# A change to a kernel

A Trainium2 kernel in Tile. Each change is traced through the code before it is run; then its result is given, and at the end why.

## The inputs

From the reference program:

~~~python
D_MODEL = 1024
BATCH = 1
SEQ = 256
DEPTH = 1
HEAD_DIM = 64
ROT_DIM = HEAD_DIM // 4
ROPE_THETA = 500000.0
NORM_EPS = 1e-6
NSA_HEADS = 8
NSA_KV_GROUPS = 2
NSA_GROUP_SIZE = NSA_HEADS // NSA_KV_GROUPS
CMP_BLOCK = 32
CMP_STRIDE = 16
SEL_BLOCK = 64
SEL_TOPN = 16
WINDOW = 512
NSA_Q_CHUNK = 32
MOBA_HEADS = 8
MOBA_BLOCK = 256
MOBA_TOPK = 3
MOBA_Q_CHUNK = 16
D_FF = 4 * D_MODEL
NSA_WIDTH = NSA_HEADS * HEAD_DIM
KV_WIDTH = NSA_KV_GROUPS * HEAD_DIM
MOBA_WIDTH = MOBA_HEADS * HEAD_DIM
OFF_KV = NSA_WIDTH
OFF_GN = OFF_KV + 6 * KV_WIDTH
OFF_M = OFF_GN + 3 * NSA_HEADS
OFF_GM = OFF_M + 3 * MOBA_WIDTH
IN_WIDTH = OFF_GM + 2 * D_MODEL
kernel_name = "hybrid_nsa_moba_gated_block"
_drawn_inputs = setup_inputs
def setup_inputs(seed: int = 0) -> dict:
    key = jax.random.key(seed)
    ks = jax.random.split(key, 17)
    f32 = jnp.float32
    def nrm(k, shape, fan_in):
        return jax.random.normal(k, shape, f32) * (fan_in ** -0.5)
    def gain(k, shape):
        return 1.0 + 0.01 * jax.random.normal(k, shape, f32)
    L = DEPTH
    return {
        "x": jax.random.normal(ks[0], (BATCH, SEQ, D_MODEL), f32),
        "norm1_g": gain(ks[1], (L, D_MODEL)),
        "w_in": nrm(ks[2], (L, D_MODEL, IN_WIDTH), D_MODEL),
        "cmp_pe_k": 0.02 * jax.random.normal(ks[3], (L, CMP_BLOCK, HEAD_DIM), f32),
        "cmp_pe_v": 0.02 * jax.random.normal(ks[4], (L, CMP_BLOCK, HEAD_DIM), f32),
        "cmp_k_w1": nrm(ks[5], (L, CMP_BLOCK * HEAD_DIM, HEAD_DIM), CMP_BLOCK * HEAD_DIM),
        "cmp_k_w2": nrm(ks[6], (L, HEAD_DIM, HEAD_DIM), HEAD_DIM),
        "cmp_v_w1": nrm(ks[7], (L, CMP_BLOCK * HEAD_DIM, HEAD_DIM), CMP_BLOCK * HEAD_DIM),
        "cmp_v_w2": nrm(ks[8], (L, HEAD_DIM, HEAD_DIM), HEAD_DIM),
        "w_up_nsa": nrm(ks[9], (L, NSA_WIDTH, D_MODEL), NSA_WIDTH),
        "w_up_moba": nrm(ks[10], (L, MOBA_WIDTH, D_MODEL), MOBA_WIDTH),
        "w_out": nrm(ks[11], (L, D_MODEL, D_MODEL), D_MODEL),
        "norm2_g": gain(ks[12], (L, D_MODEL)),
        "w_ff1": nrm(ks[13], (L, D_MODEL, D_FF), D_MODEL),
        "w_ff2": nrm(ks[14], (L, D_FF, D_MODEL), D_FF),
        "norm_f_g": gain(ks[15], (D_MODEL,)),
    }
def setup_inputs(seed=0):
    import zlib
    import numpy as np
    out = dict(_drawn_inputs(seed))
    spreads = {}
    factors = {'norm1_g': 8.0, 'cmp_pe_k': 24.138, 'cmp_pe_v': 64.0, 'norm2_g': 32.715, 'norm_f_g': 32.15}
    for name, (base, spread) in spreads.items():
        noise = np.random.default_rng([zlib.crc32(name.encode()), seed]).standard_normal(out[name].shape)
        drawn = base * np.exp(spread * noise) if base else spread * noise
        out[name] = __import__('jax').numpy.asarray(drawn.astype(out[name].dtype))
    for name, factor in factors.items():
        out[name] = (out[name] * factor).astype(out[name].dtype)
    return out
~~~

## The kernel

This version passes the check below. Parts that the changes do not touch are left out, as marked.

~~~python
from contextlib import ExitStack
import concourse.bass as bass
import concourse.tile as tile
from concourse import mybir
from concourse._compat import with_exitstack
from concourse.masks import make_identity
F32 = mybir.dt.float32
F32R = mybir.dt.float32r
AF = mybir.ActivationFunctionType
ALU = mybir.AluOpType
AX = mybir.AxisListType.X
NEG = -3.0e38
NWARM = 14
EPS = 1e-6
NCMP = 15
NSEVEN = 14
CHUNKS = (
    [(s, i, n) for i in range(2) for s, n in (("kva", 1536), ("kvb", 1632))]
    + [(s, i, 2048) for s in ("q", "qm", "km", "vm") for i in range(2)]
    + [("gm", i, 2048) for i in range(8)]
    + [("upn", i, 2048) for i in range(2)]
    + [("upm", i, 2048) for i in range(2)]
# ... lines 23 to 27 left out
NCH = len(CHUNKS)
C_Q, C_QM, C_KM, C_VM, C_GM, C_UPN, C_UPM, C_WOUT, C_FF = (
    4, 6, 8, 10, 12, 20, 22, 24, 28)
K_MASK, K_COS, K_SIN, K_CMP, K_BDK, K_BDV, K_N = 0, 128, 160, 192, 222, 252, 380
S_PE, S_W2, S_N = 0, 32, 160
@with_exitstack
def hybrid_layer(ctx: ExitStack, tc: tile.TileContext, gxd, xr, w, w1c, small, const, gf, out):
    nc = tc.nc
    act, dve, pool, pe = nc.scalar, nc.vector, nc.gpsimd, nc.tensor
    PS = bass.MemoryType.PSUM
    wp = ctx.enter_context(tc.tile_pool(name="wp", bufs=3))
    cp = ctx.enter_context(tc.tile_pool(name="cp", bufs=1))
    ps = ctx.enter_context(tc.tile_pool(name="ps", bufs=1, space=PS))
    at_stack = ExitStack()
    ap_ = at_stack.enter_context(tc.tile_pool(name="att", bufs=1))
    early_stack = ExitStack()
    ps_e = early_stack.enter_context(tc.tile_pool(name="ps_e", bufs=1, space=PS))
    ctx.enter_context(tc.manual_schedule())
    def bank(tag, name):
        return ps.tile([128, 512], F32, name=name, tag=tag)
    turn = {"acc": ["acc0", "acc1"], "tp": ["tp", "yb"]}
    def next_bank(kind):
        t = turn[kind]
        t.append(t.pop(0))
        return bank(t[-1], kind)
    def acc_tile():
        return next_bank("acc")
    def tp_tile():
        return next_bank("tp")
    pools = {}
    def s_tile(x):
        if "s" not in pools:
            early_stack.close()
            pools["s"] = at_stack.enter_context(tc.tile_pool(name="ps_s", bufs=1, space=PS))
        return pools["s"].tile([128, 2, 512], F32, name="S" + "ab"[x])
    raw, hi, lo = {}, {}, {}
    def raw_tile(c):
        raw[c] = wp.tile([128, 2048], F32, name="raw", bufs=4)
    def load_part(c, i, parts, m=1, queue=nc.sync):
        sec, j, n = CHUNKS[c]
        a, b = i * n // parts, (i + m) * n // parts
        queue.dma_start(raw[c][:, a:b], w[sec][j, :, a:b])
    def load(n):
        if n < NCH:
            c = n ^ 1 if C_FF + 4 <= n < C_FF + 2 + 2 * NSEVEN else n
            raw_tile(c)
            load_part(c, 0, 1)
    def split(c, part, parts=2, which=""):
# ... lines 76 to 78 left out
        if c not in hi:
            hi[c] = wp.tile([128, 2048], F32R, name="whi")
            lo[c] = wp.tile([128, 2048], F32R, name="wlo")
        a, b = part * n // parts, (part + 1) * n // parts
        if which != "l":
            act.activation(hi[c][:, a:b], raw[c][:, a:b], AF.Copy)
        if which != "h":
            dve.tensor_tensor(lo[c][:, a:b], raw[c][:, a:b], hi[c][:, a:b].bitcast(F32),
                              op=ALU.subtract)
    ident = cp.tile([128, 128], F32, name="ident")
    mhalf = cp.tile([128, 4], F32, name="mhalf")
    ones = cp.tile([128, 2], F32, name="ones")
    sm = cp.tile([128, S_N], F32, name="sm")
    kc_ = cp.tile([128, K_N], F32, name="kc")
    kE = ap_.tile([128, 2, 16, 32], F32, name="kE")
    raw1 = ap_.tile([128, 64], F32, name="raw1")
    gsum = ap_.tile([128, 32], F32, name="gsum")
    bdk = ap_.tile([128, 32], F32, name="bdk")
    w1 = ap_.tile([128, 2, 16, 64], F32, name="w1", tag="w1")
    xsq = ap_.tile([128, 8, 256], F32, name="xsq", tag="early")
    gx = cp.tile([128, 16 + 2048], F32, name="gx")
    raw_tile(0)
    raw_tile(1)
    def x_part(a, b):
        c0, c1 = (16 + 256 * a if a else 0), 16 + 256 * b
        nc.sync.dma_start(gx[:, c0:c1], gxd[:, c0:c1])
# ... lines 105 to 123 left out
    one = nc.const_aps.tensor(1.0, [128, 160], F32)
    pe.matmul(warm[:, 0:160], one[:, 0:128], one, start=True, stop=True, skip_group_check=True)
    for _ in range(NWARM):
        pe.transpose(warm[:, 0:128], ident, ident)
    dve.tensor_reduce(gsum, ident.rearrange("p (g i) -> p i g", g=4), op=ALU.add, axis=AX)
    pool.memset(ones, 1.0)
    pool.memset(kE[:, :, :, 30:32], 0.0)
    pool.memset(bdk[:, 30:32], 0.0)
    xT = gx[:, 16:].rearrange("p (k q) -> p k q", k=8)
    load(3)
    load(4)
    load(5)
    nc.sync.dma_start(sm, small)
    nc.sync.dma_start(kc_, const)
    g1, g2 = gx[:, 0:8], gx[:, 8:16]
    pe_sb = sm[:, S_PE:S_PE + 32].rearrange("p (s l) -> p s l", s=2)
    w2 = sm[:, S_W2:S_W2 + 128]
    cmask = kc_[:, K_MASK:K_MASK + 128]
    cos = kc_[:, K_COS:K_COS + 32].rearrange("p (t d) -> p t d", t=2)
    sin = kc_[:, K_SIN:K_SIN + 32].rearrange("p (t d) -> p t d", t=2)
    cmpm = kc_[:, K_CMP:K_CMP + 30].rearrange("p (t i) -> p t i", t=2)
    def act_tiles(name):
        return [cp.tile([128, 2048 + e], F32R, name=name + n, tag="act" + n.upper())
                for n, e in (("h", 128), ("l", 16))]
    def act_views(tiles, o):
        return (a[:, o:o + 2048].rearrange("p (k q) -> p k q", k=8) for a in tiles)
    h_tiles = act_tiles("hT")
    hTh, hTl = act_views(h_tiles, 16)
    for kt in range(8):
        act.activation(hTh[:, kt, :], xT[:, kt, :], AF.Copy, scale=g1[:, kt:kt + 1])
        if kt == 0:
            hi[0] = wp.tile([128, 2048], F32R, name="whi")
            lo[0] = wp.tile([128, 2048], F32R, name="wlo")
            dve.tensor_copy(hi[0][:, 0:384], raw[0][:, 0:384])
            split(0, 0, 4, "l")
        dve.scalar_tensor_tensor(hTl[:, kt, :], xT[:, kt, :], g1[:, kt:kt + 1],
                                 hTh[:, kt, :].bitcast(F32), op0=ALU.mult, op1=ALU.subtract)
        if kt:
            split(kt // 4 * 2, kt % 4, 4)
        if kt < 4:
            split(1, kt, 4)
    stat = cp.tile([128, 8], F32, name="stat")
    rstd = cp.tile([128, 2], F32, name="rstd")
    rstd8 = cp.tile([128, 2], F32, name="rstd8")
    def row_squares(i):
        a = slice(2 * i, 2 * i + 2)
        act.activation(xsq[:, a], xT[:, a], AF.Square)
    def row_sums(a, b, n):
        dve.tensor_tensor(xsq[:, a:a + n], xsq[:, a:a + n], xsq[:, b:b + n], op=ALU.add)
    def row_norm():
        tp = tp_tile()
        for t in range(2):
            mm(tp[:, 2 * t:2 * t + 2], xsq[:, 0, t * 128:(t + 1) * 128], ones, True, True)
        dve.tensor_scalar(stat[:, 0:2], tp[:, 0:4:2], 1.0 / 1024, EPS, op0=ALU.mult, op1=ALU.add)
        pool.tensor_tensor(rstd, stat[:, 0:2], mhalf[:, 0:2], op=ALU.pow)
    ev = []
    def at(pos, f, *a):
        ev.append((pos, f, a))
    def run_slot(mms):
        n = len(mms)
        es = sorted(ev, key=lambda e: e[0])
        ev.clear()
        j = 0
# ... lines 187 to 194 left out
    def paired(v):
        return v.rearrange("p (a b) -> p b a", a=2)
    def tok(v, turned=False):
        return v.rearrange("p (m b a) -> p m a b" if turned else "p (m a b) -> p m a b",
                           a=2, b=128)
    def mm(o, l, r, start, stop):
        if len(r.shape) > len(o.shape):
            o = o.rearrange("p (b a) -> p b a", a=2)
        pe.matmul(o, l, r, start=start, stop=stop, skip_group_check=True)
    def mm3(o, lh, ll, rh, rl, first, last):
        return [lambda: mm(o, lh, rh, first, False),
                lambda: mm(o, lh, rl, False, False),
                lambda: mm(o, ll, rh, False, last)]
    def mm3_halves(o, lh, ll, rh, rl, first, last):
        r = mm3(o, lh, ll, rh, rl, first, last)[:int(first)]
        return r + [m for x in range(2)
                    for m in mm3(o[:, 256 * x:256 * x + 256], lh, ll,
                                 *(v[:, 128 * x:128 * x + 128] for v in (rh, rl)),
                                 first, last)[int(first):]]
    def xstat(c, n, accs, kts, ks=range(4), x=None, last=7):
        r = []
        xh, xl = x or (hTh, hTl)
        h, l = hi[c], lo[c]
        order = [(t, k) for t in range(2) for k in ks]
        if c < 6 or c == C_WOUT:
            order.sort(key=lambda e: e[1])
        for t, k in order:
            kt = kts[k]
            if True:
                lh, ll = (a[:, kt, t * 128:(t + 1) * 128] for a in (xh, xl))
                r += mm3(accs[t][:, :n], lh, ll, paired(h[:, k * n:(k + 1) * n]),
                         paired(l[:, k * n:(k + 1) * n]), kt == 0, kt == last)
        return r
    def wstat(o, c, off, nk, ncol, ah, al, ks=None, first=0, last=None):
        r = []
        last = nk - 1 if last is None else last
        for k in (range(nk) if ks is None else ks):
            a = k * ncol + off
            r += mm3(o, hi[c][:, a:a + 128], lo[c][:, a:a + 128], paired(ah[:, k, :]),
                     paired(al[:, k, :]), k == first, k == last)
        return r
    def split_events(c, hs, ls):
        for i in range(2):
            at(hs[i], split, c + 2, i, 2, "h")
        for i in range(2):
            if ls[i] <= 1:
                at(ls[i], split, c + 2, i, 2, "l")
        if ls[1] <= 1:
            at(max(ls) + 0.05, load, c + 6)
    def std_events(c):
        if c == C_QM + 1:
            split_events(c, (0.0, 0.51), (0.3, 0.52))
        elif c == C_VM + 1:
            split_events(c, (0.0, 0.06), (0.09, 0.6))
        elif 9 <= c < 20 and c % 2:
            split_events(c, (0.0, 0.07 if c == 13 else 0.06), (0.09, 0.46))
        elif 9 <= c < 20:
            split_events(c, (0.0, 0.45), (0.3, 0.8 if c > 10 else 0.92))
        else:
            split_events(c, (0.0, 0.45), (0.3, 0.46))
    kva = ap_.tile([128, 2, 128], F32, name="kva")
    kcd = ap_.tile([128, 2, 4, 2, 64], F32, name="kcd")
    kvb = ap_.tile([128, 2, 408], F32, name="kvb")
    vm = ap_.tile([128, 2, 512], F32, name="vm")
    tm = {"kva": kva, "kvb": kvb, "vm": vm}
    def evac_twice(t, acc):
        act.activation(kcd[:, t], acc[:, 0:256].rearrange("p (a d) -> p a d", a=4)[:, :, None, :]
                       .to_broadcast([128, 4, 2, 64]), AF.Copy, scale=rstd[:, t:t + 1])
    def q_scale():
        act.activation(rstd8, rstd, AF.Copy, scale=0.125)
        act.activation(stat[:, 4:6], rstd, AF.Copy, scale=0.5)
    def evac_tm(sec, t, acc, n):
        if sec == "kva":
            acc, n = acc[:, 256:384], 128
        r = rstd8 if sec in ("q", "qm") else rstd
        act.activation(tm[sec][:, t, :], acc[:, :n], AF.Copy, scale=r[:, t:t + 1])
    def rope(z, nh):
        v = z.rearrange("p t (h d) -> p t h d", d=64)
        b = lambda a: a[:, :, None, :].to_broadcast([128, 2, nh, a.shape[-1]])
        tb = ap_.tile([128, 2, 8, 16], F32, name="rope")[:, :, :nh, :]
        for o, i in ((0, 8), (8, 0)):
            dve.tensor_tensor(tb[:, :, :, o:o + 8], v[:, :, :, i:i + 8], b(sin[:, :, o:o + 8]),
                              op=ALU.mult)
        dve.tensor_tensor(v[:, :, :, 0:16], v[:, :, :, 0:16], b(cos), op=ALU.mult)
        dve.tensor_tensor(v[:, :, :, 0:16], v[:, :, :, 0:16], tb, op=ALU.add)
    def transp_heads(src, dst, *parts):
        turn_heads(src, *parts)
        turned_evac(dst, *parts)
    def turn_heads(src, *parts):
        tps = U["turned"] = [tp_tile() for _ in parts]
        for i, tp in zip(parts, tps):
            for j in range(2):
                for t in range(2):
                    pe.transpose(tp[:, j * 256 + t * 128:j * 256 + t * 128 + 128],
                                 src[:, t, (2 * i + j) * 128:(2 * i + j + 1) * 128], ident)
    def turned_evac(dst, *parts):
        for i, tp in zip(parts, U["turned"]):
            heads_evac(tp.rearrange("p (a q) -> p a q", a=2), dst, i)
    def heads_evac(v, dst, i):
        ps = slice(2 * i, 2 * i + 2)
        if not isinstance(dst, tuple):
            if i == 0:
                act.activation(dst[:, ps, :], v, AF.Copy)
            else:
                dve.tensor_copy(dst[:, ps, :], v)
            return
        split_evac(v, tuple(d[:, ps, :] for d in dst))
    def split_evac(v, dst):
        h, l = dst
        act.activation(h, v, AF.Copy)
        dve.tensor_tensor(l, v, h.bitcast(F32), op=ALU.subtract)
    def qk_tiles(name, n):
        return tuple(ap_.tile([128, n, 256], F32R, name=name + x) for x in "hl")
    def transp_k(src, dst):
        tp = tp_tile()
        for t in range(2):
            pe.transpose(tp[:, t * 128:(t + 1) * 128], src[:, t, :], ident)
        split_evac(tp[:, None, 0:256], dst)
    bdv = [ap_.tile([128, 4, 128], F32R, name="bdv" + x) for x in "hl"]
    bdv_sum = xsq[:, 0:2].rearrange("p a (g d) -> p (a g) d", d=128)
    gl = ap_.tile([128, 4, 30], F32, name="gl")
    gates = (ap_.tile([128, 56], F32, name="gates")[:, 0:48]
             .rearrange("p (b q t h) -> p b q t h", b=3, q=4, t=2))
    U = {}
    def cmp_gather():
        tps = [tp_tile() for _ in range(2)]
        for s, tp in enumerate(tps):
            for g in range(2):
                for t in range(2):
                    pe.transpose(tp[:, g * 256 + t * 128:g * 256 + t * 128 + 128],
                                 kcd[:, t, 2 * s + g].rearrange("p a d -> p (a d)"), ident)
            U["kc", s] = tp
    def gather_evac(s):
        tp = U["kc", s]
        for l2 in range(2):
            p0 = l2 * 64
            v = tp[p0:p0 + 64, l2:]
            v = bass.AP(tensor=v.tensor, offset=v.offset,
                        ap=[list(v.ap[0]), [256, 2], [2, 16], [16, 15]])
            o = kE[p0:p0 + 64, s, :, 0:30].rearrange("p l (g i) -> p g l i", g=2)
            dve.tensor_tensor(
                o, v, pe_sb[p0:p0 + 64, s, None, :, None].to_broadcast([64, 2, 16, 15]),
                op=ALU.add)
    def cmp_mlp1():
        tp = tp_tile()
        for l in range(16):
            for s in range(2):
                g = 64 * s + 32 * (l % 2)
                mm(tp[g:g + 32, 0:64], kE[:, s, l, :], w1[:, s, l, :], l < 2, l >= 14)
        act.activation(raw1, tp[:, 0:64], AF.Copy)
    def cmp_sum():
        tp = tp_tile()
        for s in range(2):
            r = slice(s * 64, (s + 1) * 64)
            mm(tp[r, 0:30], raw1[r, :], gsum[r, 0:30], True, True)
        act.activation(gl[:, 0], tp[:, 0:30], AF.Copy)
        dve.tensor_tensor(gl[:, 1], gl[:, 0], gl[:, 0], op=ALU.mult)
        dve.tensor_scalar(gl[:, 1], gl[:, 1], 0.044715, 1.0, op0=ALU.mult, op1=ALU.add)
        dve.tensor_tensor(gl[:, 1], gl[:, 1], gl[:, 0], op=ALU.mult)
        act.activation(gl[:, 2], gl[:, 1], AF.Tanh, scale=0.7978845608028654)
        dve.scalar_tensor_tensor(gl[:, 3], gl[:, 2], 1.0, gl[:, 0], op0=ALU.add, op1=ALU.mult)
    def cmp_mlp2():
        tk = tp_tile()
        mm(tk[:, 0:30], w2[0:64, :], gl[0:64, 3, :], True, True)
        groups = [slice(g * 32, g * 32 + 30) for g in range(4)]
        for r in groups:
            mm(tk[r, 128:256], gl[64:128, 3, :], w2[64:128, :], True, True)
        dve.tensor_tensor(bdk[:, 0:30], tk[:, 0:30], kc_[:, K_BDK:K_BDK + 30], op=ALU.mult)
        for g, r in enumerate(groups):
            dve.tensor_tensor(bdv_sum[r, g, :], tk[r, 128:256], kc_[r, K_BDV:K_BDV + 128],
                              op=ALU.mult)
    def bdv_high():
        act.activation(bdv[0], bdv_sum, AF.Copy)
    def bdv_low():
        dve.tensor_tensor(bdv[1], bdv_sum, bdv[0].bitcast(F32), op=ALU.subtract)
    def gate_evac():
        for t in range(2):
            g = kvb[:, t, 384:408].rearrange("p (b q h) -> p b q h", b=3, q=4)
            act.activation(gates[:, :, :, t, :], g, AF.Tanh, scale=0.5)
        f = gates.rearrange("p b q t h -> p (b q t h)")
        dve.tensor_scalar(f, f, 1.0, 0.5, op0=ALU.add, op1=ALU.mult)
    qT = ap_.tile([128, 4, 256], F32, name="qT", tag="qT")
    qrT, qmT, kmT = (qk_tiles(n, 4) for n in ("qr", "qm", "km"))
    kswT = qk_tiles("ksw", 2)
    pcs = ap_.tile([128, 2, 4, 32], F32, name="pcs")
    pool.memset(pcs[:, :, :, 30:32], 0.0)
    st4 = (ap_.tile([128, 112], F32, name="st4")[:, 0:64]
           .rearrange("p (a b h) -> p a b h", a=4, h=2))
    def cmp_scores():
        tp = ps_e.tile([128, 512], F32, name="kvbacc0")
        for p in range(4):
            mm(tp[32 * p:32 * p + 32, 0:256], bdk, qT[:, p, :], True, True)
        act.activation(kva.rearrange("p t d -> p (t d)"), tp[:, 0:256], AF.Copy)
    def cmp_softmax():
        tp = ps_e.tile([128, 512], F32, name="kvbacc1")
        for t in range(2):
            pe.transpose(tp[:, t * 128:(t + 1) * 128], kva[:, t, :], ident)
        s4 = tp[:, 0:256].rearrange("p (b x) -> p b x", x=32)[:, :, 0:30]
        s4 = s4.rearrange("p b (h i) -> p b h i", h=2)
        s = (pcs.rearrange("p t q x -> p (t q) x")[:, :, 0:30]
             .rearrange("p b (h i) -> p b h i", h=2))
        for t in range(2):
            b = slice(4 * t, 4 * t + 4)
            dve.tensor_tensor(s[:, b], s4[:, b],
                              cmpm[:, t, None, None, :].to_broadcast([128, 4, 2, NCMP]), op=ALU.add)
        each = lambda a: st4[:, a, :, :, None].to_broadcast([128, 8, 2, NCMP])
        dve.tensor_reduce(st4[:, 0], s, op=ALU.max, axis=AX)
        dve.tensor_scalar(st4[:, 0], st4[:, 0], -1.0e30, None, op0=ALU.max)
        dve.tensor_tensor(s, s, each(0), op=ALU.subtract)
        act.activation(s, s, AF.Exp)
        dve.tensor_reduce(st4[:, 1], s, op=ALU.add, axis=AX)
        dve.tensor_scalar(st4[:, 1], st4[:, 1], 1.0e-30, None, op0=ALU.max)
        dve.reciprocal(st4[:, 2], st4[:, 1])
        a, b = (st4[:, i].rearrange("p (t q) h -> p t q h", t=2) for i in (3, 2))
        dve.tensor_tensor(a, b, gates[:, 0].rearrange("p q t h -> p t q h"), op=ALU.mult)
        dve.tensor_tensor(s, s, each(3), op=ALU.mult)
    def cmp_probs_t():
        tp = tp_tile()
        for t in range(2):
            pe.transpose(tp[:, t * 128:(t + 1) * 128],
                         pcs[:, t].rearrange("p q x -> p (q x)"), ident)
        U["pcT"] = ap_.tile([128, 4, 256], F32R, name="pcT", tag="qT")[:, 0:2]
        split_evac(tp[:, 0:256], (U["pcT"][:, 0], U["pcT"][:, 1]))
    yTh, yTl = {}, {}
    def y_tiles(m, **kw):
        for y, x in ((yTh, "h"), (yTl, "l")):
            y[m] = ap_.tile([128, 4, 256], F32R, name=f"yT{x}{m}", **kw)
    y_tiles("n")
    PAIRS = [[("n", p, 1), ("n", p, 2)] for p in range(4)] + [
        [("m", p, 0), ("m", p + 1, 0)] for p in (0, 2)]
    def s_views(d, t):
        S = U[d]["S"][1 - t]
        n = 128 + 128 * t
        return S[:, :, 0:2 * n].rearrange("p j (x k) -> p j x k", x=2)
    def d_scores(d):
        U[d] = {"S": [s_tile(x) for x in range(2)], "P": ap_.tile([128, 4, 384], F32, name="P"),
                "st": ap_.tile([128, 4, 8], F32, name="ust", bufs=2)}
        rows = [slice(j * 64, (j + 1) * 64) for j in range(2)]
        kind, p, _ = PAIRS[d][0]
        if kind == "n":
            for t, n in ((1, 256), (0, 128)):
                S = s_views(d, t)
                for i, (a, b_) in enumerate(((0, 0), (0, 1), (1, 0))):
                    for j, r in enumerate(rows):
                        mm(S[:, j], qrT[a][r, p, t * 128:(t + 1) * 128], kswT[b_][r, :, 0:n],
                           i == 0, i == 2)
            return
        for x in range(2):
            for i, (a, b_) in enumerate(((0, 0), (0, 1), (1, 0))):
                for t, n in ((1, 256), (0, 128)):
                    for j, r in enumerate(rows):
                        mm(s_views(d, t)[:, j, x], qmT[a][r, p + x, t * 128:(t + 1) * 128],
                           kmT[b_][r, p + x, 0:n], i == 0, i == 2)
    def d_max(d):
        st = U[d]["st"]
        for t in (1, 0):
            S = s_views(d, t)
            v = S[:, :, :, 128 * t:128 * t + 128]
            dve.tensor_tensor(v, v, cmask[:, None, None, :].to_broadcast([128, 2, 2, 128]),
                              op=ALU.add)
            o = st[:, 1, 4 * t:4 * t + 4].rearrange("p (x j) -> p j x", x=2)
            dve.tensor_reduce(o, S, op=ALU.max, axis=AX, negate=True)
    def d_exp(d, t):
        S, st, P = s_views(d, t), U[d]["st"], U[d]["P"]
        a, b = ((0, 128), (128, 384))[t]
        for x in range(2):
            for j in range(2):
                i = t * 4 + 2 * x + j
                act.activation(P[:, 2 * x + j, a:b], S[:, j, x], AF.Exp,
                               bias=st[:, 1, i:i + 1], accum_out=st[:, 2, i:i + 1])
    def d_norm(d):
        st, P = U[d]["st"], U[d]["P"]
        dve.tensor_scalar(st[:, 2], st[:, 2], 1.0e-30, None, op0=ALU.max)
        dve.reciprocal(st[:, 3], st[:, 2])
        kind, p, _ = PAIRS[d][0]
        if kind == "n":
            v = st[:, 3].rearrange("p (t x h) -> p x t h", t=2, x=2)
            dve.tensor_tensor(v, v, gates[:, 1:3, p], op=ALU.mult)
        for t, a, c in ((0, 0, 128), (1, 128, 384)):
            v = P[:, :, a:c]
            dve.tensor_tensor(v, v, st[:, 3, 4 * t:4 * t + 4, None].to_broadcast([128, 4, c - a]),
                              op=ALU.mult)
    def d_turn(d):
        S, P = U[d]["S"], U[d]["P"]
        U[d]["PT"] = ap_.tile([128, 4, 384], F32, name="PT")
        for t, cs in ((1, (128, 256)), (0, (0,))):
            T = s_views(d, t)
            for j in range(2):
                for x in range(2):
                    for c in cs:
                        o = c % 256 if t == 0 else c - 128
                        pe.transpose(T[:, j, x, o:o + 128], P[:, 2 * x + j, c:c + 128], ident)
        if d == 0:
            U["y"] = bank("yb", "yb").rearrange("p (a q) -> p a q", a=2)
    def d_turned(d):
        v = U[d]["PT"].rearrange("p (x j) k -> p j x k", x=2)
        act.activation(v[:, :, :, 128:384], s_views(d, 1), AF.Copy)
        dve.tensor_copy(v[:, :, :, 0:128], s_views(d, 0))
    def d_trans(d):
        d_turn(d)
        d_turned(d)
    def d_cmp(d):
        kind, p, _ = PAIRS[d][0]
        if kind == "n":
            for m in mm3(U["y"][:, p % 2], bdv[0][:, p], bdv[1][:, p], U["pcT"][:, 0],
                         U["pcT"][:, 1], True, False):
                m()
    def d_pv(d):
        PT = U[d]["PT"]
        for x, (kind, p, b) in enumerate(PAIRS[d]):
            y = U["y"][:, p % 2]
            for t, n0 in ((0, 0), (1, 128)):
                for j in range(2):
# ... lines 508 to 511 left out
                    rhs = PT[:, 2 * x + j, 0:256] if t == 0 else PT[:, 2 * x + j, 256:384]
                    mm(y[j * 64:(j + 1) * 64, n0:256], v, rhs,
                       t == 0 and kind == "m", t == 1 and (kind == "m" or b == 2))
    def d_yevac(d):
        kind, p, _ = PAIRS[d][0]
        n = 1 if kind == "n" else 2
        y = U["y"][:, p % 2:p % 2 + n]
        if kind not in yTh:
            y_tiles(kind, tag="qtm", bufs=2)
        h, l = yTh[kind][:, p:p + n, :], yTl[kind][:, p:p + n, :]
        act.activation(h, y, AF.Copy)
        dve.tensor_tensor(l, y, h.bitcast(F32), op=ALU.subtract)
    def unit_events(s):
        d = (s - 9) // 2
# ... lines 526 to 548 left out
    second = [ps_e.tile([128, 512], F32, name=f"kvbacc{t}") for t in range(2)]
# ... lines 550 to 585 left out
    run_slot(xstat(3, 408, second, range(4, 8)))
    groups = [("q", C_Q), ("qm", C_QM), ("km", C_KM), ("vm", C_VM)]
    n = 512
    for sec, c0 in groups:
        if sec in ("q", "qm", "km"):
            tm[sec] = ap_.tile([128, 2, 512], F32, name="qtm", bufs=2)
        if sec == "q":
            accs = [ps_e.tile([128, 512], F32, name=f"{sec}acc{t}") for t in range(2)]
        else:
            accs = [acc_tile(), acc_tile()]
        for i in range(2):
            c = c0 + i
            if c == 4:
                at(0.0, pool.memset, bdv_sum, 0.0)
                for t in range(2):
                    at(0.0, evac_tm, "kvb", t, second[t], 408)
# ... lines 602 to 646 left out
            run_slot(xstat(c, n, accs, range(4 * i, 4 * i + 4)))
    def two_blocks(c, ah, al, late=8, whole=None):
        if late < 8:
            outs = [acc_tile()[:, 0:256] for _ in range(2)]
            whole = None
            order = [range(late), range(late, 8)]
        else:
# ... lines 654 to 661 left out
    sgs = [ap_.tile([128, 2, 1024], F32, name="sga", tag="early")]
    def gm_tanh(g, t, acc):
        if g == 2 and t == 0:
            sgs.append(ap_.tile([128, 2, 1024], F32, name="sgb", tag="w1"))
        v = sgs[g // 2][:, t, 512 * (g % 2):512 * (g % 2) + 512]
        act.activation(v, acc, AF.Tanh, scale=stat[:, 4 + t:5 + t])
# ... lines 668 to 685 left out
    def up_views(i, t):
        return [v[:, t, 512 * i:512 * i + 512] for v in sgs]
    def upn_evac(i, t, acc):
        v = up_views(i, t)[0]
        dve.scalar_tensor_tensor(v, v, 1.0, acc, op0=ALU.add, op1=ALU.mult)
    def upm_evac(i, t, acc):
        va, vb = up_views(i, t)
        dve.scalar_tensor_tensor(vb, vb, 1.0, acc, op0=ALU.add, op1=ALU.mult)
        dve.tensor_tensor(va, va, vb, op=ALU.add)
    def mix_turn(i):
        T = U["mix", i] = s_tile(i)
        for x in range(2):
            for m in range(2):
                for t in range(2):
                    a = (4 * i + 2 * x + m) * 128
                    pe.transpose(T[:, x, m * 256 + t * 128:m * 256 + t * 128 + 128],
                                 sgs[0][:, t, a:a + 128], ident)
    def mix_views(i, x):
        k = 4 * i + 2 * x
        return [U["mix", i][:, x]] + [v[:, k:k + 2].rearrange("p k q -> p (k q)")
                                      for v in (mxh, mxl)]
    def mix_high(i, x):
        T, h, _ = mix_views(i, x)
        act.activation(h, T, AF.Copy, scale=0.5)
    def mix_low(i, x):
        T, h, l = mix_views(i, x)
        dve.scalar_tensor_tensor(l, T, 0.5, h.bitcast(F32), op0=ALU.mult, op1=ALU.subtract)
    for sec, c0, kind, evac in (("upn", C_UPN, "n", upn_evac), ("upm", C_UPM, "m", upm_evac)):
        for i in range(2):
# ... lines 715 to 734 left out
    FB = {}
    xg = gx[:, 16:].rearrange("p (t d) -> p t d", t=2)
    def open_ff():
        at_stack.close()
        FB["p"] = ctx.enter_context(tc.tile_pool(name="ff", bufs=1))
        FB["o"] = ctx.enter_context(tc.tile_pool(name="ps_o", bufs=1, space=PS))
        p = FB["p"]
        p.tile([128, 96], F32, name="gap")
        FB["h2h"] = p.tile([128, 8, 256], F32R, name="h2h")
        FB["h2l"] = p.tile([128, 8, 256], F32R, name="h2l")
        p.tile([128, 16], F32, name="gap2")
        FB["gfb"] = p.tile([128, 1024], F32, name="gfb")
        FB["x1"] = p.tile([128, 2, 1024], F32, name="x1")
        FB["scr"] = p.tile([128, 1024], F32, name="fscr")
        FB["fst"] = p.tile([128, 64], F32, name="fst")
    def gamma_rows(j):
        r = slice(32 * j, 32 * j + 32)
        pool.dma_start(FB["gfb"][r], gf[None, :].to_broadcast([32, 1024]))
    def x1_add(h, t, acc):
        x, v = (a[:, t, 512 * h:512 * h + 512] for a in (xg, FB["x1"]))
        for s in (slice(0, 256), slice(256, 512)) if h and t else (slice(0, 512),):
            dve.tensor_tensor(v[:, s], x[:, s], acc[:, s], op=ALU.add)
    def x1_turn(h):
        for k2 in (2 * h, 2 * h + 1):
            T = U["x1T", k2] = o_bank(k2).rearrange("p (m q) -> p m q", m=2)
            for m in range(2):
                for t in range(2):
                    a = (2 * k2 + m) * 128
                    pe.transpose(T[:, m, t * 128:(t + 1) * 128], FB["x1"][:, t, a:a + 128], ident)
    def h2_high(h):
        for k in range(4 * h, 4 * h + 4):
            act.activation(FB["h2h"][:, k, :], U["x1T", k // 2][:, k % 2], AF.Copy,
                           scale=g2[:, k:k + 1])
    def h2_low(h):
        for k in range(4 * h, 4 * h + 4):
            dve.scalar_tensor_tensor(FB["h2l"][:, k, :], U["x1T", k // 2][:, k % 2],
                                     g2[:, k:k + 1], FB["h2h"][:, k, :].bitcast(F32),
                                     op0=ALU.mult, op1=ALU.subtract)
    def lo_late(pos, c):
        for k in range(2):
            at(pos, split, c + 2, k, 2, "l")
        at(pos + 0.01, load, c + 6)
    def o_bank(k):
        return FB["o"].tile([128, 512], F32, name=f"o{k}")
# ... lines 779 to 811 left out
        run_slot(xstat(c, 512, accs, range(4 * (i % 2), 4 * (i % 2) + 4), x=(mxh, mxl)))
    A = {}
    def squares(i, outs, whole):
        r = FB["p"].tile([128, 2, 256], F32, name="ur", bufs=2)
        aq = FB["p"].tile([128, 8, 128], F32, name="aq", bufs=2)
        A[i] = [aq]
        if whole is None:
            for m in range(2):
                act.activation(r[:, m], outs[m], AF.Relu)
        else:
            act.activation(r.rearrange("p a q -> p (a q)"), whole, AF.Relu)
        act.activation(aq[:, 0:4].rearrange("p (m a) b -> p m a b", a=2),
                       tok(r.rearrange("p m q -> p (m q)"), True), AF.Square)
    def act_parts(i, which):
        a, b = (1, 8) if i < NSEVEN else (0, 4)
        aq = A[i][0]
        if which == "h":
            if i == 0:
                FB["p"].tile([128, 64], F32, name="gap3")
            if i == 15:
                A[i] += [FB["p"].tile([128, 4, 128], F32R, name=n + "z", tag=n, bufs=2)
                         for n in ("sh", "sl")]
            else:
                A[i] += [FB["p"].tile([128, 7, 128], F32R, name=n, bufs=2) for n in ("ah", "al")]
            act.activation(A[i][1][:, 0:b - a], aq[:, a:b], AF.Copy)
        else:
            dve.tensor_tensor(A[i][2][:, 0:b - a], aq[:, a:b], A[i][1][:, 0:b - a].bitcast(F32),
                              op=ALU.subtract)
    def rstd2():
        fst = FB["fst"]
        for t in range(2):
            act.activation(FB["scr"], FB["x1"][:, t, :], AF.Square, accum_out=fst[:, t:t + 1])
        dve.tensor_scalar(fst[:, 2:4], fst[:, 0:2], 1.0 / 1024, EPS, op0=ALU.mult, op1=ALU.add)
        dve.reciprocal(fst[:, 4:6], fst[:, 2:4])
        dve.tensor_scalar(fst[:, 6:7], fst[:, 5:6], 1.0 / 32, None, op0=ALU.mult)
    W, singles = {}, {}
    def seven(c):
        return c < NCH and CHUNKS[c][0] == "ff2" and CHUNKS[c][1] < NSEVEN
    def sums(c):
        b = raw[c].rearrange("p (b n) -> p b n", b=4)
        T = W[c]
        aq = A[CHUNKS[c][1]][0]
        dve.tensor_tensor(T[:, 0], b[:, 1], b[:, 0], op=ALU.add)
        dve.tensor_tensor(aq[:, 4:6], aq[:, 1:3], aq[:, 0, None, :].to_broadcast([128, 2, 128]),
                          op=ALU.subtract)
        dve.tensor_tensor(T[:, 2], b[:, 3], T[:, 0], op=ALU.add)
        dve.tensor_tensor(aq[:, 6], aq[:, 1], aq[:, 5], op=ALU.add)
        dve.tensor_tensor(T[:, 3], b[:, 2], T[:, 2], op=ALU.add)
        dve.tensor_tensor(aq[:, 7], aq[:, 3], aq[:, 6], op=ALU.subtract)
    def wt_tile(shape, dtype, name, i):
        if i % 3 == 2:
            return cp.tile(shape, dtype, name=name + "c", tag="actH")
        return FB["p"].tile(shape, dtype, name=name, tag="wt", bufs=2)
    def sum_load(i):
        if i < NSEVEN:
            T = W[C_FF + 3 + 2 * i] = wt_tile([128, 4, 512], F32, "wt", i)
            pool.dma_start(T[:, 1], w["ff2"][i, :, 1536:2048])
            pool.dma_start(T[:, 1], w["ff2"][i, :, 0:512], accum_op=ALU.add)
    def w_singles(c, which):
        v = raw[c][:, 512:2048]
        if which == "h":
            singles[c] = [FB["p"].tile([128, 1536], F32R, name=n, tag=n, bufs=2)
                          for n in ("sh", "sl")]
            act.activation(singles[c][0], v, AF.Copy)
        else:
            dve.tensor_tensor(singles[c][1], v, singles[c][0].bitcast(F32), op=ALU.subtract)
    def w_parts(c, which):
        v = W[c].rearrange("p b n -> p (b n)")
        if which == "h":
            hi[c] = wp.tile([128, 2048], F32R, name="whi")
            lo[c] = wp.tile([128, 2048], F32R, name="wlo")
            act.activation(hi[c], v, AF.Copy)
        else:
            dve.tensor_tensor(lo[c], v, hi[c].bitcast(F32), op=ALU.subtract)
    SEVEN = (("1", 0, 0), ("7", 3, 4), ("5", 4, 3), ("6", 5, 5), ("2", 2, 1), ("3", 6, 2),
             ("4", 1, 6))
    P = {}
    def seven_mms(i, c):
        r = []
        _, ah, al = A[i]
        last = i == NSEVEN - 1
        for name, ka, kb in (SEVEN[k] for k in ((0, 3, 2, 1, 4, 5, 6) if last else range(7))):
            if kb < 3:
                h, l = (paired(x[:, kb * 512:(kb + 1) * 512]) for x in singles[c])
            else:
                h, l = (paired(x[c][:, (kb - 3) * 512:(kb - 2) * 512]) for x in (hi, lo))
            f = mm3_halves if name == SEVEN[-1][0] and not last else mm3
            r += f(P[name], ah[:, ka], al[:, ka], h, l, i == 0, last)
        return r
    def combine(step):
# ... lines 902 to 904 left out
        def into(t, s, y):
            dve.scalar_tensor_tensor(x1[:, t, s], y, fst[:, 4 + t:5 + t], x1[:, t, s],
                                     op0=ALU.mult, op1=ALU.add)
        if step == 0:
            act.activation(u, P["6"], AF.Copy)
            into(1, lo_, P["1"])
            dve.tensor_tensor(u, P["1"], u, op=ALU.subtract)
        elif step == 1:
            dve.scalar_tensor_tensor(v, u, -1.0, P["5"], op0=ALU.mult, op1=ALU.subtract)
            dve.tensor_tensor(u, u, P["7"], op=ALU.add)
            into(0, lo_, u)
        else:
            into(1, hi_, v)
            dve.tensor_tensor(v, v, P["7"], op=ALU.subtract)
            into(0, hi_, v)
    PARTS = {0: [(0, 0, 512), (0, 512, 512)], 1: [(1, 0, 512), (1, 512, 512)]}
    LAST = [(1, 512, 256), (1, 768, 256)]
    order = PARTS[0] + PARTS[1]
    ops = {}
    def ff2_mms(i, c, p):
        t, c0, n = p
        _, ah, al = A[i]
        r = []
        for k in range(2):
            a = ((1, 0), (2, 3))[k][c0 // 512] * 512
            b = slice(c0 % 512 // 2, (c0 % 512 + n) // 2)
            h, l = (paired(x[c][:, a:a + 512])[:, b] for x in (hi, lo))
            r += mm3(ops[p][:, 0:n], ah[:, 2 * k + t], al[:, 2 * k + t], h, l,
                     k == 0 and p == order[1] and i == NSEVEN,
                     k == 1 and i == 15)
        return r
    def slot_events(c):
        if seven(c + 2):
            if c + 2 == C_FF + 3:
                at(0.1, w_singles, c + 2, "h")
                at(0.12, sums, c + 2)
                at(0.15, w_parts, c + 2, "h")
                at(0.2, w_singles, c + 2, "l")
                at(0.3, load, c + 6)
                at(0.35, w_parts, c + 2, "l")
                at(0.36, sum_load, 3)
            else:
                at(0.01, w_parts, c + 2, "h")
                at(0.1, w_parts, c + 2, "l")
                at(0.11, sum_load, CHUNKS[c + 2][1] + 3)
                at(0.4, act_parts, CHUNKS[c + 2][1], "h")
                at(0.6, act_parts, CHUNKS[c + 2][1], "l")
        elif c + 2 < NCH - 1:
            if c == C_FF + 2:
                at(0.03, act_parts, 0, "h")
                at(0.07, act_parts, 0, "l")
            if c < C_FF + 2:
                if c == C_FF:
                    at(0.05, split, c + 2, 0, 2, "h")
                    at(0.06, split, c + 2, 0, 2, "l")
                    at(0.3, split, c + 2, 1, 2, "h")
                    at(0.31, split, c + 2, 1, 2, "l")
                else:
                    at(0.05, split, c + 2, 0, 1, "h")
                    at(0.46, split, c + 2, 0, 1, "l")
                at(0.51, load, c + 6)
            else:
                if seven(c + 3):
                    at(0.05, w_singles, c + 3, "h")
                    at(0.06, sums, c + 3)
                    at(0.3, w_singles, c + 3, "l")
                    at(0.31, load, c + 6)
                at(0.08, split, c + 2, 0, 1, "h")
                at(0.46, split, c + 2, 0, 1, "l")
                at(0.51, load, c + 6 + seven(c + 3))
        if c == NCH - 4:
            hi[c + 3], lo[c + 3] = (wt_tile([128, 2048], F32R, n, i)
                                    for n, i in (("whz", 14), ("wlz", 15)))
            at(0.55, split, c + 3, 0, 1)
        if c == NCH - 5:
            at(0.75, act_parts, 14, "h")
            at(0.76, act_parts, 14, "l")
    fst, x1, scr = None, None, None
    for i in range(3):
        sum_load(i)
    for c in range(C_FF, NCH - 2):
        sec, i, _ = CHUNKS[c]
        if c == C_FF:
            at(0.01, x1_add, 1, 1, accs[1])
            at(0.2, x1_turn, 1)
            at(0.21, h2_high, 1)
            at(0.22, h2_low, 1)
        slot_events(c)
        for f, a in prev:
            at(0.02, f, *a)
        prev = []
        if sec == "ff1":
            if i == 0:
                turn["acc"] = ["acc1", "tp"]
            elif i == 1:
                turn["acc"] = ["yb"]
            mms, outs, whole = two_blocks(c, FB["h2h"], FB["h2l"], 8 if i else 4)
            turn["acc"] = ["acc0"]
            run_slot(mms)
            prev = [(squares, (i, outs, whole))]
        elif i < NSEVEN:
            if i == 0:
                P.update({n: o_bank(k) for k, n in enumerate("1756")})
# ... lines 1008 to 1024 left out
    def final_a(p, j):
# ... lines 1026 to 1029 left out
        if p == LAST[1]:
            act.activation(scr[:, s], y, AF.Square, scale=fst[:, 6:7], accum_out=last_sum)
            return
        dve.scalar_tensor_tensor(x, y, fst[:, 4 + t:5 + t], x1[:, t, s], op0=ALU.mult,
                                 op1=ALU.add)
        if p == LAST[0]:
            dve.tensor_tensor_reduce(scr[:, s], x, x, 1.0 / 1024, 0.0, ALU.mult, ALU.add,
                                     st[:, j:j + 1])
            two_sums(1)
        else:
            act.activation(scr[:, s], x, AF.Square, scale=1.0 / 32, accum_out=st[:, j:j + 1])
        dve.tensor_tensor(xg[:, t, s], x, FB["gfb"][:, s], op=ALU.mult)
    def two_sums(t):
        st = fst[:, 8 + 6 * t:14 + 6 * t]
        dve.scalar_tensor_tensor(st[:, 3:4], st[:, 0:1], EPS, st[:, 1:2], op0=ALU.add,
                                 op1=ALU.add)
    def final_pow(t):
        st = fst[:, 8 + 6 * t:14 + 6 * t]
        if t:
            act.activation(st[:, 5:6], last_sum, AF.Sqrt, bias=st[:, 3:4])
            dve.reciprocal(st[:, 4:5], st[:, 5:6])
        else:
            pool.tensor_tensor(st[:, 4:5], st[:, 3:4], mhalf[:, 0:1], op=ALU.pow)
    def final_b(t, parts):
        st = fst[:, 8 + 6 * t:14 + 6 * t]
        rows = out[t * 128:(t + 1) * 128, :]
        for a, b, eng in parts:
# ... lines 1057 to 1059 left out
            elif t and a >= 768:
                dve.scalar_tensor_tensor(v, ops[LAST[1]][:, 0:256], st[:, 4:5], v, op0=ALU.mult,
                                         op1=ALU.mult)
            else:
                dve.tensor_scalar(v, v, st[:, 4:5], None, op0=ALU.mult)
            (nc.scalar if eng and t else nc.sync).dma_start(rows[:, a:b], v)
    def last_gamma():
        act.activation(xg[:, 1, 768:1024], FB["gfb"][:, 768:1024], AF.Copy, scale=fst[:, 5:6])
        act.activation(fst[:, 7:8], fst[:, 3:4], AF.Sqrt)
    def first_part():
        dve.scalar_tensor_tensor(ops[LAST[1]][:, 0:256], x1[:, 1, 768:1024], fst[:, 3:4],
                                 whole[:, 256:512], op0=ALU.mult, op1=ALU.add)
    last_sum = o_bank(0)[:, 0:1]
    at(0.0, last_gamma)
# ... lines 1074 to 1087 left out
def _blocks(a, rows, cols):
    R, C = a.shape
    a = a.reshape(R // rows, rows // 128, 128, C // cols, cols)
    a = a.transpose(3, 0, 2, 1, 4)
    return a.reshape(-1, 128, rows // 128 * cols)
def _halves(a, n):
    s = a.shape
    return a.reshape(-1, n // 2, 2).swapaxes(1, 2).reshape(s)
def _layout(np, inp):
# ... lines 1097 to 1128 left out
    cols = [np.asarray(inp[n])[0].reshape(16, 128).T for n in ("cmp_pe_k", "cmp_pe_v")]
    w2 = np.concatenate([np.asarray(inp[n])[0] for n in ("cmp_k_w2", "cmp_v_w2")], 0)
    cols += [w2, w2]
    small = np.concatenate(cols, 1)
    t = np.arange(256)
    inv = (500000.0 ** (-np.arange(0, 16, 2) / 16.0)).astype(f)
    ang = (t.astype(f)[:, None] * inv[None, :]).astype(np.float64)
    cos, sin = np.cos(ang).astype(f), np.sin(ang).astype(f)
    rows = lambda a: a.reshape(2, 128, -1).transpose(1, 0, 2).reshape(128, -1)
    r = np.arange(128)
    con = np.zeros((128, K_N), f)
    con[:, K_MASK:K_MASK + 128] = np.where(r[None, :] <= r[:, None], 0.0, NEG)
    con[:, K_COS:K_COS + 32] = rows(np.concatenate([cos, cos], 1))
    con[:, K_SIN:K_SIN + 32] = rows(np.concatenate([-sin, sin], 1))
    end = np.arange(NCMP) * 16 + 31
    con[:, K_CMP:K_CMP + 30] = rows(np.where(end[None, :] <= t[:, None], 0.0, NEG).astype(f))
    con[:, K_BDK:K_BDK + 30] = 0.5 * (r[:, None] // 64 == np.arange(30)[None, :] // 15)
    con[:, K_BDV:K_BDV + 128] = 0.5 * (r[:, None] % 32 // 15 == r[None, :] // 64)
    return ({k: c(v) for k, v in d.items()}, c(w1), c(small), con,
            c(np.asarray(inp["norm_f_g"])), c(gx),
            c(rows(np.asarray(inp["x"])[0])))
def kernel(**inputs):
# ... lines 1151 to 1156 left out
    def ext(name, a):
        arrays[f"in_{name}_dram"] = a
        return nc.dram_tensor(f"in_{name}_dram", a.shape, F32, kind="ExternalInput").ap()
    aps = {k: ext(k, v) for k, v in w.items()}
    args = [ext("gx", gx), ext("xr", xr), aps, ext("w1", w1), ext("small", small), ext("const", con), ext("gf", gf)]
    out = nc.dram_tensor("out_0_dram", (256, 1024), F32, kind="ExternalOutput").ap()
# ... lines 1163 to 1167 left out
~~~

## The check

Each version is built for the chip and then run in the instruction-level simulator with its race detector on. The run must end, and the outputs must be finite and agree with the reference within bounds. A version can fail by a data race, a semaphore race, a deadlock, NaN or inf, wrong values, a read of memory that it has not written, or a refusal by the build. The simulator fills memory that was never written with NaN and refuses most reads of bytes that still belong to an earlier tile. Tile gives a tile its slot at its first write; tiles of one tag take their slots in the order in which the code first writes them, while other ready work may be reordered; a deadlock over slots is found when the kernel is built.

## Change 1, to the kernel above

~~~diff
--- before.py
+++ after.py
@@ -312,7 +312,9 @@
         split_evac(tp[:, None, 0:256], dst)
     bdv = [ap_.tile([128, 4, 128], F32R, name="bdv" + x) for x in "hl"]
     bdv_sum = xsq[:, 0:2].rearrange("p a (g d) -> p (a g) d", d=128)
-    gl = ap_.tile([128, 4, 30], F32, name="gl")
+    gl = ap_.tile([128, 3, 30], F32, name="gl")
+    gl4 = ap_.tile([128, 4, 32], F32, name="gl4")
+    pool.memset(gl4[:, :, 30:32], 0.0)
     gates = (ap_.tile([128, 56], F32, name="gates")[:, 0:48]
              .rearrange("p (b q t h) -> p b q t h", b=3, q=4, t=2))
     U = {}
@@ -352,13 +354,13 @@
         dve.tensor_scalar(gl[:, 1], gl[:, 1], 0.044715, 1.0, op0=ALU.mult, op1=ALU.add)
         dve.tensor_tensor(gl[:, 1], gl[:, 1], gl[:, 0], op=ALU.mult)
         act.activation(gl[:, 2], gl[:, 1], AF.Tanh, scale=0.7978845608028654)
-        dve.scalar_tensor_tensor(gl[:, 3], gl[:, 2], 1.0, gl[:, 0], op0=ALU.add, op1=ALU.mult)
+        each = lambda i: gl[:, i, None, :].to_broadcast([128, 4, 30])
+        dve.scalar_tensor_tensor(gl4[:, :, 0:30], each(2), 1.0, each(0), op0=ALU.add, op1=ALU.mult)
     def cmp_mlp2():
         tk = tp_tile()
-        mm(tk[:, 0:30], w2[0:64, :], gl[0:64, 3, :], True, True)
+        mm(tk[:, 0:30], w2[0:64, :], gl4[0:64, 0, 0:30], True, True)
         groups = [slice(g * 32, g * 32 + 30) for g in range(4)]
-        for r in groups:
-            mm(tk[r, 128:256], gl[64:128, 3, :], w2[64:128, :], True, True)
+        mm(tk[:, 128:256], gl4[64:128].rearrange("p g i -> p (g i)"), w2[64:128, :], True, True)
         dve.tensor_tensor(bdk[:, 0:30], tk[:, 0:30], kc_[:, K_BDK:K_BDK + 30], op=ALU.mult)
         for g, r in enumerate(groups):
             dve.tensor_tensor(bdv_sum[r, g, :], tk[r, 128:256], kc_[r, K_BDV:K_BDV + 128],
@@ -847,17 +849,19 @@
     W, singles = {}, {}
     def seven(c):
         return c < NCH and CHUNKS[c][0] == "ff2" and CHUNKS[c][1] < NSEVEN
-    def sums(c):
+    def sums(c, part=3):
         b = raw[c].rearrange("p (b n) -> p b n", b=4)
         T = W[c]
         aq = A[CHUNKS[c][1]][0]
-        dve.tensor_tensor(T[:, 0], b[:, 1], b[:, 0], op=ALU.add)
-        dve.tensor_tensor(aq[:, 4:6], aq[:, 1:3], aq[:, 0, None, :].to_broadcast([128, 2, 128]),
-                          op=ALU.subtract)
-        dve.tensor_tensor(T[:, 2], b[:, 3], T[:, 0], op=ALU.add)
-        dve.tensor_tensor(aq[:, 6], aq[:, 1], aq[:, 5], op=ALU.add)
-        dve.tensor_tensor(T[:, 3], b[:, 2], T[:, 2], op=ALU.add)
-        dve.tensor_tensor(aq[:, 7], aq[:, 3], aq[:, 6], op=ALU.subtract)
+        if part & 1:
+            dve.tensor_tensor(T[:, 0], b[:, 1], b[:, 0], op=ALU.add)
+            dve.tensor_tensor(aq[:, 4:6], aq[:, 1:3], aq[:, 0, None, :].to_broadcast([128, 2, 128]),
+                              op=ALU.subtract)
+        if part & 2:
+            dve.tensor_tensor(T[:, 2], b[:, 3], T[:, 0], op=ALU.add)
+            dve.tensor_tensor(aq[:, 6], aq[:, 1], aq[:, 5], op=ALU.add)
+            dve.tensor_tensor(T[:, 3], b[:, 2], T[:, 2], op=ALU.add)
+            dve.tensor_tensor(aq[:, 7], aq[:, 3], aq[:, 6], op=ALU.subtract)
     def wt_tile(shape, dtype, name, i):
         if i % 3 == 2:
             return cp.tile(shape, dtype, name=name + "c", tag="actH")
@@ -966,7 +970,8 @@
             else:
                 if seven(c + 3):
                     at(0.05, w_singles, c + 3, "h")
-                    at(0.06, sums, c + 3)
+                    at(0.06, sums, c + 3, 1)
+                    at(0.075, sums, c + 3, 2)
                     at(0.3, w_singles, c + 3, "l")
                     at(0.31, load, c + 6)
                 at(0.08, split, c + 2, 0, 1, "h")
~~~

### Trace

1. The hunks, in order.
 - Hunk 1: `gl` shrinks from `[128, 4, 30]` to `[128, 3, 30]`. A new `gl4 [128, 4, 32]` F32 joins pool `ap_` (bufs=1, own tag), and `pool.memset(gl4[:, :, 30:32], 0.0)` is added.
 - Hunk 2: `cmp_sum` writes `gl4[:, :, 0:30]` through broadcast reads of `gl`. `cmp_mlp2` reads `gl4`, and four M=30 matmuls into `tk[r, 128:256]` become one M=128 matmul.
 - Hunk 3: `sums` gains `part=3`, and its six DVE instructions fall under bits 1 and 2.
 - Hunk 4: in `slot_events`, one event at 0.06 becomes two, at 0.06 (part 1) and 0.075 (part 2).

2. Names and leftover reads. Does any printed line still read `gl[:, 3]`? The old readers were the final write in `cmp_sum` and the two operand reads in `cmp_mlp2`, and all three now use `gl4`. The remaining uses are `gl[:, 0]`, `gl[:, 1]` and `gl[:, 2]`, all inside three rows. `each` is a local lambda of `cmp_sum`, and `cmp_softmax` has its own local `each`. No name clash.

3. Who writes `gl4` before the matmul reads it? The matmul takes `gl4[64:128].rearrange("p g i -> p (g i)")`, which is 4*32 = 128 contiguous elements per partition. Columns 32g to 32g+29 come from the `scalar_tensor_tensor` for g = 0..3. Columns 32g+30 and 32g+31 come from the memset, over all 128 partitions. The union is every byte. The memset is on Pool, the write on DVE and the read on PE. All are accesses of one Tile tile, so Tile draws both edges to the matmul. The other read, `gl4[0:64, 0, 0:30]`, needs only the DVE write.

4. Legality of the new DVE instruction. Its inputs are `gl[:, i, None, :].to_broadcast([128, 4, 30])`, with steps [row, 0, 1]. Its output is `[128, 4, 30]` with step 32 between groups. Shapes agree, everything is SBUF fp32, both inputs start at partition 0, and the scalar is the immediate 1.0. For g = 0..3 the value is (tanh + 1) * gl[:, 0], the former `gl[:, 3]` repeated. The output is a different tile from both inputs, so nothing overlaps. The Pool memset writes SBUF, not PSUM, with a 2-element inner run; legal.

5. The merged matmul. lhsT is [64, 128] on partitions 64–127, rhs `w2[64:128, :]` is [64, 128] on the same partitions, and the output is [128, 128] in columns 128–255 of one bank. N = 128 fits. Row start 64 with K = 64 and 128 output columns is a shape `d_scores` also uses, with `r = slice(64, 128)` and a 128-token stationary operand. Output partition 32g+i receives the sum over d of gl4[64+d, g, i] * w2[64+d, :].
 - First group: partitions 0..29 hold blocks (0..29), as the old g = 0 matmul wrote.
 - Middle: g = 2 lands on 64..93.
 - Last: g = 3 lands on 96..125.
 Partitions 30, 31, 62, 63 and so on receive zero. `bdv_sum[r, g, :]` reads only 32g..32g+29, so values match.

6. Accumulation bits. The new matmul has start set, so by the Trainium skill's PSUM page it clears the bits of the whole bank on the written quadrants but not the data. The first matmul's result in columns 0:30 stays, and no later matmul adds to either range. `dve.tensor_tensor(bdk[:, 0:30], tk[:, 0:30], ...)` still reads good data.

7. Is there a bank conflict between the two matmuls of `cmp_mlp2`? The first uses array rows 0–63 and the second rows 64–127, both into bank `tk`. The PSUM page warns that two TensorE writes from different row tiles into one bank × quadrant can collide. The pair existed before: row-0 K=64 with 128 outputs, followed by row-64 matmuls into each of the four quadrants. The new form has the same two row positions, the same bank and the same quadrants, with one following write instead of four. The checker has therefore met this exact pair in every quadrant, and the change adds no new pairing. On silicon the exposure remains; as a new failure in this check it has no support.

8. `sums` in parts. Part 1 writes T0 and aq4:6. Part 2 reads T0 and aq5, writing T2, aq6, T3 and aq7. Are the halves kept in order? `run_slot` sorts by position, and 0.06 precedes 0.075. The per-engine order T0, aq4:6, T2, aq6, T3, aq7 is kept. The default `part=3` serves the call `at(0.12, sums, c + 2)` with both halves.

9. What can fall between 0.06 and 0.075? In slot C_FF+2 = 30, `at(0.07, act_parts, 0, "l")` does. It reads `A[0]`'s aq and writes `A[0][2]`, while the sums for chunk 33 use `A[1]`'s aq, the other of two buffers, so it shares no bytes. In a middle slot such as 40 nothing printed lies between, and the next is the split at 0.08. The last trips have the same positions, and once `seven(c + 3)` is false neither half is queued.

10. Are both halves finished before consumers and reloads? `w_parts(33, "h")` is at 0.01 of slot 31, after slot 30. `act_parts(1, "h")` is at 0.4 there. `load` at 0.31 refills a raw slot after 0.075. All first writes of tagged tiles keep their order, so no slot cycle appears.

11. Space, in bytes per partition at 32-byte padding, since `ap_` grows by 384 + 512 - 480 = 416.
 - `wp`: raw 32768 + whi 24576 + wlo 24576 = 81920.
 - `cp`: 512 + 32 + 32 + 640 + 1536 + 8256 + 8704 + 8256 + 96 = 28064.
 - `ap_` before: kE, raw1, gsum and bdk 4608; w1 and early 16384; kva 1024; kcd 4096; kvb 3264; vm 4096; qtm 8192; rope 1024; qr, qm and km 24576; ksw 4096; bdv 4096; gl 480; gates 224; qT 4096; pcs 1024; st4 448; yT 8192; P and PT 12288; ust 256. Sum 102464.
 Total before is 212448, after 212864. The SBUF page gives about 208 KiB usable, which is 212992, leaving 128 bytes. It fits on the printed lines. The partly left out stretches could hold another small tile, and the page's figure is approximate, so this is thin.

12. The ff phase. `at_stack.close()` precedes the `ff` pool, whose own size is untouched. Its tiles overlay shifted `ap_` addresses, and every overlaid reader is earlier in program order, so waits may move but cannot form a cycle.

13. Weighing. The riskiest new access is the full-width read of `gl4[64:128]`, closed by `pool.memset(gl4[:, :, 30:32], 0.0)` together with the `gl4[:, :, 0:30]` write. The one open doubt is the 128-byte margin of step 11, which would surface as a build refusal. The forecast is a pass.

Verdict before the run: it passes the check (chance of passing: 82 in 100).

### Result

The version was refused by the build.

~~~text
ValueError: Not enough space for pool "att" with 100.46875 kb per partition, max_allocated=0 in MemoryType.SB. There was 100.4375 kb per partition left
  Pool allocated at kernel.py:42
  line 1169, in kernel: hybrid_layer(tc, *args, out)
~~~

## Trying a fix

The message says that pool "att" asks for 100.46875 kb per partition, 102880 bytes, where 100.4375 kb, 102848 bytes, is left: 32 bytes too many. Step 11's sum for `ap_` agrees: 102464 before plus 416. Its doubt came true because its space left, 103008 bytes, was 160 too high, likely through left-out lines or a reservation. The old pool had 384 bytes to spare. `gl4` adds 512, while `gl` falls only from 480 to 384, since its 360 bytes are padded. The `gl4` line sets the fault off. A repair must free 32 bytes and keep all 128 columns of `gl4`. `gl` is the place: after the Tanh nothing reads the polynomial in `gl[:, 1]`, so the Tanh can overwrite it and the third row can go.

~~~diff
--- before.py
+++ after.py
@@ -313,5 +313,5 @@
     bdv = [ap_.tile([128, 4, 128], F32R, name="bdv" + x) for x in "hl"]
     bdv_sum = xsq[:, 0:2].rearrange("p a (g d) -> p (a g) d", d=128)
-    gl = ap_.tile([128, 3, 30], F32, name="gl")
+    gl = ap_.tile([128, 2, 30], F32, name="gl")
     gl4 = ap_.tile([128, 4, 32], F32, name="gl4")
     pool.memset(gl4[:, :, 30:32], 0.0)
@@ -354,7 +354,7 @@
         dve.tensor_scalar(gl[:, 1], gl[:, 1], 0.044715, 1.0, op0=ALU.mult, op1=ALU.add)
         dve.tensor_tensor(gl[:, 1], gl[:, 1], gl[:, 0], op=ALU.mult)
-        act.activation(gl[:, 2], gl[:, 1], AF.Tanh, scale=0.7978845608028654)
+        act.activation(gl[:, 1], gl[:, 1], AF.Tanh, scale=0.7978845608028654)
         each = lambda i: gl[:, i, None, :].to_broadcast([128, 4, 30])
-        dve.scalar_tensor_tensor(gl4[:, :, 0:30], each(2), 1.0, each(0), op0=ALU.add, op1=ALU.mult)
+        dve.scalar_tensor_tensor(gl4[:, :, 0:30], each(1), 1.0, each(0), op0=ALU.add, op1=ALU.mult)
     def cmp_mlp2():
         tk = tp_tile()
~~~

`gl` now takes 240 bytes, padded to 256, so the pool asks for 102752 bytes against 102848 left, with 96 to spare. The Tanh writes exactly the elements it reads, as `act.activation(s, s, AF.Exp)` already does, and Tile orders it between the DVE instructions. Values stay the same. What remains is a fault the refusal hid: the merged matmul, the split sums, or the shifted addresses under the ff pool. None looks wrong, so a pass is likely. Chance of passing: 88 in 100.

The patched version failed with a data race.

~~~text
PsumBankConflict: PSUM bank conflict (core 0): PE WRITE(tp_521) and the earlier PE WRITE(tp_521) both use PSUM bank 3, partitions 0-31, and nothing orders them: the earlier instruction is PE instruction #209 and engine PE is only synchronized with PE instructions through #194. PSUM collision: two Tensor Engine matmuls from different row tiles (stationary operands at SBUF partitions 0 and 64, tiling mode 64x128) write the same PSUM bank quadrant (partitions 0-127 and 0-127) without ordering. The PE array runs different row tiles of one tiling mode concurrently; on trn2 this is NRT error 1004 (PSUM_COLLISION) at 4 or more fp32 columns per matmul and silently wrong sums at 1-2 columns. Order the two with a semaphore wait, or put them on different banks. (neuron-cc's scheduler fences such pairs, in a pass concourse does not run; Tile serializes the accesses to each PSUM bank.)
[cut]
~~~

### A second try, on top of the first

The refusal by the build is gone: the first try freed the space, and a race that it hid now shows. The two PE writes to `tp_521` are the matmuls of `cmp_mlp2` into `tk`. The first has its stationary operand `w2[0:64, :]` on partitions 0 to 63, the merged one has `gl4[64:128]` on 64 to 127, and both are 128 columns wide, mode 64x128. They may therefore run at once in one bank's quadrants, and PE is synchronized only through #194, not with #209. Step 7 took this for the old pair, but the old second matmuls were 30 columns wide, another tiling mode. The merge set it off. A repair can use another bank, a wait or an explicit drain, or unlike modes. Halving the first matmul keeps the merge and leaves the bank rotation of `tp_tile` alone. The rest of the message is cut.

~~~diff
--- before.py
+++ after.py
@@ -359,5 +359,6 @@
     def cmp_mlp2():
         tk = tp_tile()
-        mm(tk[:, 0:30], w2[0:64, :], gl4[0:64, 0, 0:30], True, True)
+        for r in (slice(0, 64), slice(64, 128)):
+            mm(tk[r, 0:30], w2[0:64, r], gl4[0:64, 0, 0:30], True, True)
         groups = [slice(g * 32, g * 32 + 30) for g in range(4)]
         mm(tk[:, 128:256], gl4[64:128].rearrange("p g i -> p (g i)"), w2[64:128, :], True, True)
~~~

Each half now has 64 stationary columns, mode 64x64 on row tile 0, so the merged 64x128 matmul no longer shares its mode. The halves share one row tile and write disjoint partitions, in the output form `cmp_sum` uses for 30 columns. Each start clears only its own quadrants, and the values are the same. The risk is that the detector orders 64x64 against 64x128 differently from the old 64x32 pair, or that a later fault is still hidden. Chance of passing: 83 in 100.

The patched version passed the check.

The build accepts the pool and the detector no longer reports the pair in `tk`; the patched version was not run on a chip. The patch cures both faults: the pool fits, and the two row tiles no longer share one tiling mode. Between them it relies on unlike modes, as the kernel before the change did, and adds no wait. It keeps the merged matmul and gives up one matmul of the saving, three in `cmp_mlp2` against five before. The message also offers different banks. No run tested the split `sums` alone.

## Why change 1 failed

Two rules decide the case. The first comes from the build: pool "att" must fit in what the earlier pools leave per partition. The kernel before the change kept to it with 384 bytes to spare, and the change asked for 416 more.

The second comes from the detector, and the Trainium skill's PSUM page has it too: two TensorE writes from different row tiles of one tiling mode must not meet unordered in one bank and quadrant. Queue order does not keep them apart, and within one tile Tile adds nothing to it between two TensorE accesses to one bank.

Before the change, the value matmuls wrote 30 output partitions each, so they ran in a narrower mode than the 128-column key matmul in front of them. That difference of mode was the only protection. The merge gave both one tiling mode, 64x128, on different row tiles, and so removed the protection. The refusal hid this, since no program existed to run.

The trace in hindsight. Step 11 went wrong at "It fits on the printed lines" and "leaving 128 bytes". Its `ap_` total was right to the byte. The false part is the budget: it took the SBUF page's approximate 208 KiB as exactly 212992 bytes. What holds the missing bytes is not printed. A margin of 128 bytes against an approximate figure closes nothing, and step 13 still forecast a pass on it.

Step 7 went wrong too, at "this exact pair" and "the change adds no new pairing". It compared row positions, bank and quadrants but not the tiling mode. The old second matmuls had 30 stationary columns and the new one has 128, which is a new pairing. The run after the first try reported that collision, so step 7's "no support" for a failure in this check was false. Step 13's "The one open doubt" is false with it, since the pair of step 7 was a second one.

To carry over. When a change adds a tile to a nearly full SBUF pool, add up every pool with padding, and treat a margin of a few hundred bytes against the page's approximate usable size as unproven. When it widens or merges a matmul, compare row tile, tiling mode, bank and quadrant with its neighbours: a pair that was safe only by unlike modes may become a collision.
